# A change to a kernel

A Trainium2 kernel in raw Bass. Each change is traced through the code before it is run; then its result is given, and at the end why.

## The inputs

From the reference program:

~~~python
D_MODEL = 1024
BATCH = 1
SEQ = 512
DEPTH = 2
GRID_W = 64
CTX_LEN = 256
HEAD_DIM = 64
N_MIXERS = 4
GROUP_HEADS = D_MODEL // (N_MIXERS * HEAD_DIM)
GROUP_WIDTH = GROUP_HEADS * HEAD_DIM
KV_HEADS = GROUP_HEADS // 2
KV_WIDTH = KV_HEADS * HEAD_DIM
Q_BLOCK = 128
WINDOW = 128
ROPE_THETA = 10000.0
GLA_DK = HEAD_DIM // 2
GLA_KW = GROUP_HEADS * GLA_DK
GLA_GATE_RANK = 16
GLA_GATE_TAU = 16.0
GLA_CHUNK = 64
MLSTM_CHUNK = 64
D_FF = 4 * D_MODEL
N_MOD = 6
EPS = 1e-6
NEG = -1e30
IN_SPLITS = (GROUP_WIDTH, KV_WIDTH, KV_WIDTH,
             GROUP_WIDTH, KV_WIDTH, KV_WIDTH,
             GLA_KW, GLA_KW, GROUP_WIDTH, GROUP_WIDTH, 2 * GLA_GATE_RANK,
             GROUP_WIDTH, GROUP_WIDTH, GROUP_WIDTH, GROUP_WIDTH,
             2 * GROUP_HEADS, 2 * GROUP_HEADS)
IN_WIDTH = sum(IN_SPLITS)
kernel_name = 'hybrid_parallel_heads_dit_block'
_drawn_inputs = setup_inputs
def setup_inputs(seed: int = 0) -> dict:
    key = jax.random.key(seed)
    ks = jax.random.split(key, 24)
    f32 = jnp.float32
    nrm = lambda k, shape, s: jax.random.normal(k, shape, f32) * s
    D = D_MODEL
    return {
        'x': nrm(ks[0], (BATCH, SEQ, D), 1.0),
        'c': nrm(ks[1], (BATCH, D), 1.0),
        'ctx': nrm(ks[2], (BATCH, CTX_LEN, D), 1.0),
        'c_ctx': nrm(ks[3], (D,), 1.0),
        'w_mod': nrm(ks[4], (DEPTH, D, N_MOD * D), 0.5 * D ** -0.5),
        'b_mod': nrm(ks[5], (DEPTH, N_MOD * D), 0.02),
        'g_norm1': 1.0 + nrm(ks[6], (DEPTH, D), 0.02),
        'g_norm2': 1.0 + nrm(ks[7], (DEPTH, D), 0.02),
        'w_in': nrm(ks[8], (DEPTH, D, IN_WIDTH), D ** -0.5),
        'g_q_a': 1.0 + nrm(ks[9], (DEPTH, HEAD_DIM), 0.02),
        'g_k_a': 1.0 + nrm(ks[10], (DEPTH, HEAD_DIM), 0.02),
        'g_q_b': 1.0 + nrm(ks[11], (DEPTH, HEAD_DIM), 0.02),
        'g_k_b': 1.0 + nrm(ks[12], (DEPTH, HEAD_DIM), 0.02),
        'sink_b': nrm(ks[13], (DEPTH, GROUP_HEADS), 0.5),
        'w_gla_gate': nrm(ks[14], (DEPTH, 2, GLA_GATE_RANK, GLA_KW), GLA_GATE_RANK ** -0.5),
        'b_gla_gate': nrm(ks[15], (DEPTH, 2, GLA_KW), 0.1),
        'g_gla_out': 1.0 + nrm(ks[16], (DEPTH, HEAD_DIM), 0.02),
        'b_mlstm_i': nrm(ks[17], (DEPTH, 2, GROUP_HEADS), 0.1),
        'b_mlstm_f': 3.0 + nrm(ks[18], (DEPTH, 2, GROUP_HEADS), 0.5),
        'g_mlstm_out': 1.0 + nrm(ks[19], (DEPTH, HEAD_DIM), 0.02),
        'w_out': nrm(ks[20], (DEPTH, D, D), D ** -0.5),
        'w_mlp1': nrm(ks[21], (DEPTH, D, D_FF), D ** -0.5),
        'w_mlp2': nrm(ks[22], (DEPTH, D_FF, D), D_FF ** -0.5),
    }
def setup_inputs(seed=0):
    import zlib
    import numpy as np
    out = dict(_drawn_inputs(seed))
    spreads = {}
    factors = {'g_norm1': 6.718,
     'g_norm2': 4.381,
     'g_q_a': 8.0,
     'g_k_a': 8.0,
     'g_q_b': 8.0,
     'g_k_b': 8.0,
     'sink_b': 8.0,
     'b_gla_gate': 8.0,
     'g_gla_out': 8.0,
     'b_mlstm_i': 64.0,
     'g_mlstm_out': 64.0}
    for name, (base, spread) in spreads.items():
        noise = np.random.default_rng([zlib.crc32(name.encode()), seed]).standard_normal(out[name].shape)
        drawn = base * np.exp(spread * noise) if base else spread * noise
        out[name] = __import__('jax').numpy.asarray(drawn.astype(out[name].dtype))
    for name, factor in factors.items():
        out[name] = (out[name] * factor).astype(out[name].dtype)
    return out
~~~

## The kernel

This version passes the check below. Parts that the changes do not touch are left out, as marked.

~~~python
import numpy as np
import concourse.bass as bass
from concourse import mybir
F32 = mybir.dt.float32
F32R = mybir.dt.float32r
BF16 = mybir.dt.bfloat16
U8 = mybir.dt.uint8
ALU = mybir.AluOpType
ACT = mybir.ActivationFunctionType
AX_X = mybir.AxisListType.X
P = 128
D_MODEL = 1024
SEQ = 512
# ... lines 14 to 17 left out
HD = 64
KD = D_MODEL // P
TILES = T // P
LAT_TILES = SEQ // P
GLA_DK = 32
GATE_RANK = 16
GLA_TAU = 16.0
ROPE_THETA = 10000.0
EPS = 1e-6
BIG = 1e30
N_MOD = 6
WC = 256
MOD_SLOTS = N_MOD * D_MODEL // WC
IN_SLOTS = 12
OUT_SLOTS = D_MODEL // WC
QUARTERS = 4
BLOCKS = 4
PROJ = IN_SLOTS + OUT_SLOTS
LAYER_SLOTS = PROJ + QUARTERS * 2 * BLOCKS
PHASES = 14
FIRST_MODS = 8
FEATS = 13
G_OF = (0, 0, 1, 2, 2, 3)
MOD_AT = ((0, 0), (0, 1), (1, 0), (2, 0), (2, 1), (3, 0), (3, 1), (4, 0))
IN_MODS = len(MOD_AT)
OUT_MODS = (8, 0)
Q_MODS = 2
# ... lines 45 to 52 stand in the diff
B_TILES = ("21", "11", "12", "22")
Y_PHASES = (1, 2, 5)
FRESH = (0, 1, 2)
PAST_SUMS = (1, 4, 5)
LAST_OF_X = {8: (0, 0), 11: (1, 1), 12: (0, 1), 13: (1, 0)}
PREP_AT = 41
OUT_PARTS = ((0, 4), (4, 7), (7, 8))
LOW_PARTS = 4
KEEP_PARTS = 3
FEAT_OF = {(0, 0): 6, (0, 1): 7, (1, 0): 12, (3, 0): 10, (3, 1): 11, (4, 0): 8, (4, 1): 9,
           (6, 0): 0, (6, 1): 1, (7, 0): 2, (7, 1): 3, (8, 0): 4, (8, 1): 5}
GROUPS = [(s, m) for s in range(IN_SLOTS) for m in range(2) if (s, m) != (1, 1)]
VC_SLOT, VD_SLOT, VAB_SLOT, R_SLOT = 2, 5, 9, 10
LEVELS_AT = 22
IN_BANK = (4, 5, 6, 7, 6)
GATE_U = 4
Q_FEATS = (0, 1, 3, 4, 6, 8, 9)
ORDER = ((4, 5, 0, 1, 2, 3), (5, 4, 3, 2, 1, 0))
LEVELS = (64, 32, 16, 8, 4, 2, 1)
C_IDENT, C_BLOCK, C_SWAP = 0, P, 2 * P
C_COS = 3 * P
C_SIN = C_COS + SEQ
C_SEL = C_SIN + SEQ
C_HM = C_SEL + 8
C_KEEP = C_HM + 8
C_LEVEL = C_KEEP
C_LEFT = C_LEVEL + 8 * P
# ... lines 80 to 109 left out
def build(nc, x_in, ctx_in, w_big, w_mod, vecs, consts, gla_gate, rows, out):
    def place(name, off, shape, dt=F32):
        return nc.alloc_sbuf_tensor_at(name, [P] + list(shape), dt, offset=off)
# ... lines 113 to 121 left out
    raw = [keep(f"raw{r}", [KD, WC]) for r in range(2)]
# ... lines 123 to 166 left out
    TB = T * 4
    RH = cur[0]
    RS = RH + KD * TB
    RU = RS + KD * TB
    RV = RU + 16 * TB
    END = RV + 6 * 260 * 4 + 6 * 256 * 4 + 6 * 512 * 4
    assert END <= nc.sbuf_usable_end, (END, nc.sbuf_usable_end)
    h_hi = place("h_hi", RH, [KD, T], F32R)
    h_lo = place("h_lo", RS, [KD, T], F32R)
    yT_ab = place("yT_ab", RH, [4, T])
    y_d = place("y_d", RH + 4 * TB, [TILES, 256])
    SLOT = KD * WC * 4
    xin = [place(f"xin{j}", RU + j * D_MODEL * 4, [D_MODEL]) for j in range(TILES)]
    first_at = [RS, RS + 2 * SLOT, RU + 3 * SLOT, RU + 5 * SLOT, RS + SLOT, RH + 2 * SLOT, RU + 4 * SLOT, w_lo_at + SLOT]
    first_mod = [place(f"first_mod{j}", a, [KD, WC]) for j, a in enumerate(first_at)]
    cload = place("cload", RU, [C_ALL - C_KEEP])
    mod_b = place("mod_b", RU + SLOT, [KD, WC])
    vin = place("vin", RH, [P])
    vin1 = place("vin1", RH + P * 4, [P])
    mod_rows = place("mod_rows", RV + 6 * T * 4, [4 * WC])
    sqx = [place(f"sqx{j}", RV + j * D_MODEL * 4, [KD, P]) for j in range(2)]
    xout = place("xout", RH, [LAT_TILES, D_MODEL])
    tmp = [place(f"tmp{i}", RV + i * TB, [T]) for i in range(8)]
# ... lines 190 to 196 left out
    vd1 = place("vd1", RV, [TILES, 4, 65])
    sig_r = place("sig_r", SPARE, [3, 256])
    vc = place("vc", RV + 6 * 260 * 4, [TILES, 256])
    ro = place("ro", RV + 6 * 516 * 4, [TILES, 512])
    yT_hi = place("yT_hi", RU, [KD, T], F32R)
    yT_lo = place("yT_lo", RU + KD * TB, [KD, T], F32R)
    h_mlp = place("h_mlp", RH, [KD, T])
# ... lines 204 to 206 left out
    op_at = (RU + KD * TB, RU + KD * TB + 2 * OPB, RV + OPB)
    op_hi = [place(f"op_hi{r}", a, [4, HALF], F32R) for r, a in enumerate(op_at)]
    op_lo = [place(f"op_lo{r}", a + OPB, [4, HALF], F32R) for r, a in enumerate(op_at)]
    op_t = [place(f"op_t{r}", a + OPB, [4, HALF]) for r, a in enumerate(op_at)]
    t2b = place("t2b", RV, [4, HALF])
    row_cm = place("row_cm", RV + 3 * OPB, [D_MODEL])
    sqt = [hid[:, 2 * i:2 * i + 2, HALF:T] for i in range(2)]
    sqa = [hid[:, 2 * i:2 * i + 2, 0:HALF] for i in range(2)]
    raw_m = place("raw_m", RS, [KD, WC])
    raw21 = place("raw21", RS + SLOT, [KD, WC])
    raw22 = place("raw22", RS + 2 * SLOT, [KD, WC])
    mlp_raw = {"11": raw[0], "12": raw[1], "21": raw21, "22": raw22}
    HALF1 = SEQ // 2
    OPB1 = 4 * HALF1 * 4
    HB1 = KD * SEQ * 4
    h_mlp1 = place("h_mlp1", RH, [KD, SEQ])
    hid1 = place("hid1", RU, [KD, SEQ])
    hid_hi1 = place("hid_hi1", RU + HB1, [KD, SEQ], F32R)
    hid_lo1 = place("hid_lo1", RU + 2 * HB1, [KD, SEQ], F32R)
    op1_at = (RH + HB1, RS, RV + HB1)
    op_hi1 = [place(f"op_hi1{r}", a, [4, HALF1], F32R) for r, a in enumerate(op1_at)]
    op_lo1 = [place(f"op_lo1{r}", a + OPB1, [4, HALF1], F32R) for r, a in enumerate(op1_at)]
    op_t1 = [place(f"op_t1{r}", a + OPB1, [4, HALF1]) for r, a in enumerate(op1_at)]
    t2b1 = place("t2b1", RV, [4, HALF1])
# ... lines 231 to 237 left out
    prob = [place(f"prob{i}", RS + 6 * i * TB, [2, T]) for i in range(2)]
    probT = [place(f"probT{i}", RS + (2 + 2 * i) * TB, [12, P]) for i in range(2)]
# ... lines 240 to 244 left out
    ktc = [place(f"ktc{d}", RU + d * TB, [T]) for d in range(2)]
    r1 = place("r1", RU + 4 * TB, [T])
    r2 = place("r2", RU + 5 * TB, [T])
    lsf = place("lsf", SPARE, [T])
    bb = [place(f"bb{d}", RU + (6 + d) * TB, [T]) for d in range(2)]
    eqk = [place(f"eqk{b}", RV + 6 * 516 * 4 + b * 2 * TB, [2, T]) for b in range(2)]
    sacc = place("sacc", RX, [4, T])
    snap = place("snap", RX + 4 * TB, [2, TILES, 256])
    qe = [ft[6], ft[7]]
    qdb = place("qdb", RS, [4, T])
    ktd = place("ktd", RS + 4 * TB, [TILES, 256])
    o = RU
    wb = [place(f"wb{b}", o + b * 4096, [2, 4, P]) for b in range(2)]
    o += 8192
    vw = place("vw", o, [2, 4, 65])
    o += 2080
    t1 = place("t1", o, [2, 4, 65])
    t2 = place("t2", o + 2080, [2, 4, 65])
    hh = place("hh", o + 4160, [2, 4, 64])
    cst_d = place("cst_d", o + 6208, [2, 2, 2, 65])
    dd = place("dd", o + 8288, [2, 4])
    rd = place("rd", o + 8320, [2, 4])
    assert o + 8352 <= RU + 10 * TB
    sq_c = place("sq_c", RU + 8 * TB, [TILES, 256])
    sq_d = place("sq_d", RS, [TILES, 256])
    y_c = vc
    ps = nc.alloc_psum_tensor("ps", [P, 4096], F32)
# ... lines 272 to 279 stand in the diff
        return ps[:, b * 512 + a:b * 512 + a + n]
    def heads_of(nt):
        return ps[:, 2048:4096].rearrange("p (h c) -> p h c", h=4)[:, :, 0:nt * P]
    def pair(g, a=0, n=1024):
        return bank(2 * (g % 2), a, n)
    S = {}
    def sem(name):
        if name not in S:
            S[name] = nc.alloc_semaphore(name)
        return S[name]
    def tile_landed(name):
        return sem(f"tile_landed{('11', '12', '21', '22').index(name)}")
    def cols(j, n=1):
        return slice(j * P, (j + n) * P)
    def bc(ap, n):
        return ap.unsqueeze(2).to_broadcast([ap.shape[0], ap.shape[1], n])
    def in_mod(l, s, m):
        return FIRST_MODS + MOD_AT.index((s, m)) if l == 0 and (s, m) in MOD_AT else None
    def out_mod(l, k):
        return FIRST_MODS + IN_MODS + k
    MLP_MODS = FIRST_MODS + IN_MODS + OUT_MODS[0]
    MODS_1 = MLP_MODS + QUARTERS * Q_MODS
    assert 2 * (DEPTH * MOD_SLOTS - MODS_1) == ROWS
    MODS_L1 = MOD_SLOTS - 4
    def wide(t):
        return t[:].rearrange("p k m -> p (k m)").rearrange("p (k n) -> p k n", k=4)
    def chunk(t, c_):
# ... lines 307 to 313 left out
    def slot_landed(j):
        return sem(f"slot_landed{j}")
# ... lines 316 to 330 left out
    def key_span(m, j):
# ... lines 332 to 343 left out
        return lo, list(range(k0, k1 + 1)) + [4, 5], masks
# ... lines 345 to 383 left out
    def group_of(s, m):
        return GROUPS.index((s, m))
# ... lines 386 to 395 left out
        return tile[:, 0:n].rearrange("p (n w h) -> p n w h", w=2, h=LEVELS[li - 1])[:, :, hf, :]
    def level_ref(l, li, d):
        h = LEVELS[li - 1]
        at = level_half(bb[d], l, li, d)[:, :, h - 1 if d == 0 else 0]
        return bc(at, h)
    blk = nc.Block()
    with blk:
        @blk.sync
        def _(sp):
            sp.dma_start(vin[0:V_ALL, :], vecs[0:V_ALL, :]).then_inc(sem("c_landed"), 16)
            sp.dma_start(vin1[0:LV1, :], vecs[V_ALL:V_ALL + LV1, :]).then_inc(sem("c_landed"), 16)
            sp.dma_start(cst[:], consts[:, 0:C_KEEP]).then_inc(sem("c_landed"), 16)
            for j in range(TILES):
                src = x_in[cols(j), :] if j < LAT_TILES else ctx_in[cols(j - LAT_TILES), :]
                sp.dma_start(xin[j][:], src).then_inc(sem(f"tile_landed{j}"), 16)
            mods = Tally()
            los, sums, wts = Tally(), Tally(), Tally()
            def load_mod(idx, to=raw[1]):
                if mods.term is not None or mods.n > 0:
                    sp.wait_ge(sem("mod_summed"), mods.at(0))
                sp.dma_start(to[:], idx).then_inc(sem("mod_landed"), 16)
                mods.add()
            def load_w(idx, w):
                if w == PROJ:
                    sp.wait_ge(sem("mw_lo"), 2 * PHASES * (QUARTERS - 1) + 24)
                elif w > 0:
# ... lines 422 to 432 stand in the diff
                if isinstance(i, int):
                    src = wslot(n + 2 * BLOCKS * i)
                else:
                    src = w_big[bass.ds(i[0] * (2 * BLOCKS) + n + 2 * BLOCKS * i[1], 1)].rearrange(
                        "o p (k m) -> p (o k) m", k=KD)
                sp.dma_start(mlp_raw[name][:], src).then_inc(tile_landed(name), 16)
            def wslot(n):
                return w_big[n].rearrange("p (k m) -> p k m", k=KD)
            def mslot(n):
                return w_mod[n].rearrange("p (k m) -> p k m", k=KD)
            load_w(wslot(0), 0)
            for i in range(FIRST_MODS // 2):
                for j in (i, FIRST_MODS // 2 + i):
                    sp.dma_start(first_mod[j][:], mslot(j)).then_inc(slot_landed(j), 16)
            load_mod(mslot(FIRST_MODS))
            load_w(wslot(1), 1)
            sp.wait_ge(sem("x_trans"), TILES)
            sp.dma_start(mod_b[:], mslot(FIRST_MODS + 1)).then_inc(sem(f"tile_landed{TILES - 1}"), 16)
            mods.add()
            sp.dma_start(cload[:], consts[:, C_KEEP:C_ALL]).then_inc(sem("masks_landed"), 16)
            sp.wait_ge(sem("cs_ready"), 1)
            sp.dma_start(cs_row.rearrange("o (k p) -> p (o k)", p=P), cs[:, :, 0],
                         allow_slow_non_contiguous=True).then_inc(sem("row_landed"), 16)
            for l in range(DEPTH):
                sp.dma_start(rowc[:], rows[l:l + 1, :].to_broadcast([P, rows.shape[1]])).then_inc(sem("lay_landed"), 16)
                sp.dma_start(wg[:], gla_gate[l]).then_inc(sem("lay_landed"), 16)
                w0, d0 = l * PROJ, l * LAYER_SLOTS
                for s in range(IN_SLOTS):
                    for m in range(2):
# ... lines 462 to 470 stand in the diff
                        ks = slice(s * KD // KEEP_PARTS, (s + 1) * KD // KEEP_PARTS)
                        sp.dma_start(x_keep.rearrange("p (k t) -> p k t", k=KD)[:, ks, :],
                                     xT[:, ks, :]).then_inc(sem("x_kept"), 16)
                if l == 0:
                    load_mod(mslot(out_mod(l, 0)))
                sp.wait_ge(sem("qk_ready"), 6 * (l + 1))
                sp.wait_ge(sem("x_kept"), 16 * KEEP_PARTS * (l + 1))
                sp.dma_start(xT[:], x_keep.rearrange("p (k t) -> p k t", k=KD)).then_inc(sem("x_back"), 16)
                load_w(wslot(d0 + IN_SLOTS + 2), w0 + IN_SLOTS + 2)
                if l == 0:
                    load_mod(mslot(out_mod(l, 1)))
                load_w(wslot(d0 + IN_SLOTS + 3), w0 + IN_SLOTS + 3)
                if l == DEPTH - 1:
                    def load1(name, n, q):
                        sp.dma_start(mlp_raw[name][:], wslot(d0 + PROJ + 2 * BLOCKS * q + n)).then_inc(tile_landed(name), 16)
                    def block1(name, q):
                        load1(name, ("11", "12", "21", "22").index(name), q)
                    def op_store1(P_):
                        sp.wait_ge(sem("op_lo"), OP1 + 4 + P_)
                        for x, t in enumerate((op_hi1, op_lo1)):
                            sp.dma_start(op_cache1[P_, x].rearrange("p (k t) -> p k t", k=4),
                                         t[P_ % 3][:].bitcast(F32)).then_inc(slot_landed(P_ % 3), 16)
                    def op_load1(P_, q, q_before, P_before):
                        sp.wait_ge(sem("big_done"), big1(q_before, P_before, 1))
                        for x, t in enumerate((op_hi1, op_lo1)):
# ... lines 496 to 506 stand in the diff
                            if q == 0:
                                op_store1(P_)
                            elif P_ >= 3:
                                op_load1(P_, q, q, P_ - 3)
                        more = q + 1 < QUARTERS
                        for P_ in range(4):
                            operand1(P_)
                        sp.wait_ge(sem("mw_sum"), SUM1 + 8 * q + 4)
                        load1("21", BLOCKS, q)
                        operand1(4)
                        operand1(5)
                        if q > 0:
                            operand1(6)
                        sp.wait_ge(sem("mw_lo"), lo1(q, 4, 1))
                        load1("11", BLOCKS + 1, q)
                        if q == 0:
                            operand1(6)
                        sp.wait_ge(sem("mw_lo"), lo1(q, 5, 1))
                        load1("12", BLOCKS + 2, q)
                        if more:
                            op_load1(1, q + 1, q, 4)
                        sp.wait_ge(sem("mw_lo"), lo1(q, 6, 1))
                        load1("22", BLOCKS + 3, q)
                        if more:
                            op_load1(2, q + 1, q, 5)
                            op_load1(0, q + 1, q, 6)
                            for s, name in enumerate(B_TILES):
# ... lines 534 to 549 left out
                sp.wait_ge(sem("row_landed"), 16)
                sp.dma_start(row_cm[:], cs_row.to_broadcast([P, D_MODEL])).then_inc(sem("row_landed"), 16)
                bigs = Tally()
                bigs.n = slot_done(PROJ - 1)
                def mlp_loads(i, off, first, last):
                    def mod(j):
                        if i is None:
                            load_mod(mslot(MLP_MODS + Q_MODS * off + j), raw_m)
                        else:
                            load_mod(w_mod[bass.ds(i * Q_MODS + (MLP_MODS + Q_MODS * off + j), 1)]
# ... lines 560 to 562 left out
                    def op_store(P_):
                        sp.wait_ge(sem("op_lo"), 4 + P_)
                        for x, t in enumerate((op_hi, op_lo)):
                            sp.dma_start(op_cache[P_, x].rearrange("p (k t) -> p k t", k=4),
                                         t[buf(P_)][:].bitcast(F32)).then_inc(slot_landed(buf(P_)), 16)
                    def op_load(P_, ahead=0):
                        sp.wait_ge(sem("big_done"), bigs.at(2 * op_user_before(P_) + 2 + 2 * PHASES * ahead))
                        for x, t in enumerate((op_hi, op_lo)):
                            sp.dma_start(t[buf(P_)][:].bitcast(F32),
                                         op_cache[P_, x].rearrange("p (k t) -> p k t", k=4)).then_inc(slot_landed(buf(P_)), 16)
                    def row_pair(r, ahead=0):
                        n = MODS_1 + Q_ROWS // 2 * (off + ahead - 1) + r
                        if r > 0:
                            sp.wait_ge(sem("row_done"), rows_n.at(2 * r))
                        if i is None:
                            src = mslot(n)
                        else:
                            src = w_mod[bass.ds(i * (Q_ROWS // 2) + n, 1)].rearrange("o p (k m) -> p (o k) m", k=KD)
                        sp.dma_start(raw_m[:], src).then_inc(sem("row_landed"), 16)
# ... lines 582 to 607 left out
                    if not first:
                        sp.wait_ge(sem("row_done"), rows_n.at(Q_ROWS))
# ... lines 610 to 612 left out
                        sp.wait_ge(sem("mw_sum"), sums.at(8 + 4))
                        block("21", 1, 0)
                        sp.wait_ge(sem("mw_lo"), los.at(PHASES + 10))
                        block("11", 1, 0)
                        sp.wait_ge(sem("mw_lo"), los.at(PHASES + 12))
                        block("12", 1, 0)
                        op_load(0, 1)
                        sp.wait_ge(sem("mw_lo"), los.at(PHASES + 14))
                        block("22", 1, 0)
                        op_load(1, 1)
                        sp.wait_ge(sem("mod_summed"), mods.at(0))
                        row_pair(0, 1)
                        op_load(2, 1)
                    sums.add(16)
                    los.add(2 * PHASES)
                    bigs.add(2 * PHASES)
                    if not first:
                        rows_n.add(Q_ROWS)
                rows_n = Tally()
                looped = [(sums, 16), (los, 2 * PHASES), (mods, Q_MODS), (bigs, 2 * PHASES), (rows_n, Q_ROWS)]
                mlp_loads(None, 0, True, False)
                with sp.Fori(0, QUARTERS - 2) as i:
                    for t, per in looped:
                        t.enter(i, per)
                    mlp_loads(i, 1, False, False)
                for t, per in looped:
                    t.leave(QUARTERS - 2)
# ... lines 640 to 647 stand in the diff
                sp.wait_ge(sem(done), n)
                sp.dma_start(out.rearrange("(j p) c -> p j c", p=P)[:, :, k0 * P:k1 * P],
                             xout[:, :, k0 * P:k1 * P]).then_inc(sem("out_stored"), 16)
            sp.wait_ge(sem("out_stored"), 16 * len(OUT_PARTS))
        @blk.gpsimd
        def _(gp):
            def low(n, r):
                gp.wait_ge(sem("hi_ready"), n)
                for x in range(LOW_PARTS):
                    ks = slice(x * KD // LOW_PARTS, (x + 1) * KD // LOW_PARTS)
                    ins = nc.gpsimd.tensor_tensor(w_lo[r][:, ks, :], raw[0][:, ks, :],
                                                  w_hi[r][:, ks, :].bitcast(F32), ALU.subtract)
                ins.then_inc(sem("lo_ready"), 1)
            def lows(a, b):
                with gp.Fori(0, (b - a) // 2) as i:
                    low(i * 2 + (a + 1), 0)
                    low(i * 2 + (a + 2), 1)
            c = {}
            def T_(name):
                return c.setdefault(name, Tally())
            def gla_step(l, q):
                n = n_q(l)
                def exponents(li):
                    ek = eqk[li % 2][:, 1, :]
                    tt = nc.gpsimd.tensor_tensor
                    tt(level_half(ek, l, li, 0), level_ref(l, li, 0), level_half(bb[0], l, li, 0), ALU.subtract)
# ... lines 674 to 726 left out
        def _(act):
# ... lines 728 to 732 left out
            def split_hi(w, i=None):
# ... lines 734 to 745 left out
                nc.scalar.activation(w_hi[w % 2][:], raw[0][:], ACT.Copy).then_inc(sem("hi_ready"), 1)
# ... lines 747 to 775 left out
            def rstd(at, src):
                act.wait_ge(sem("ms_ready"), T_("ms").add())
                step(nc.scalar.activation(tmp[3][:, at], src, ACT.Ln, bias=eps[:, 0:1], scale=1.0 / D_MODEL))
                nc.scalar.activation(tmp[3][:, at], tmp[3][:, at], ACT.Exp, scale=-0.5).then_inc(sem("rstd_ready"), 1)
            def norm_mlp(l, n_t, high_w):
# ... lines 781 to 784 left out
                for th in range(2):
                    at = slice(th * h, (th + 1) * h)
                    step(nc.scalar.activation(tmp[3][:, at], bank(4, th * h, h), ACT.Ln, bias=eps[:, 0:1],
                                              scale=1.0 / D_MODEL))
# ... lines 789 to 967 left out
            def in_proj(l):
                scale = {6: GLA_DK ** -0.5, 10: HD ** -0.5, 11: HD ** -0.5}
                pending = None
                for s in range(IN_SLOTS):
                    for m in range(2):
# ... lines 973 to 976 left out
                        if s > 0 and in_mod(l, s, m) is not None:
                            pending = MOD_AT.index((s, m))
# ... lines 979 to 996 left out
            def attention(l):
# ... lines 998 to 1025 left out
                for u, (m, j, p) in enumerate(pairs):
# ... lines 1027 to 1103 left out
            def mlp_quarter1(q):
                def high_a1(P_):
                    if P_ >= 3:
                        act.wait_ge(sem("big_done"), big1(0, P_ - 3, 1))
                        act.wait_ge(slot_landed(P_ % 3), op_landed1(0, P_ - 3))
# ... lines 1109 to 1115 left out
                def past_sums1(P_, c_):
# ... lines 1117 to 1125 left out
                    else:
                        act.wait_ge(sem("hid_ev"), EV1 + 6 * q + 2 * PAST_SUMS.index(P_) + c_ + 1)
# ... lines 1128 to 1158 left out
            def mlp_quarter(l, n_t, first, last, norm_next=False):
                h = n_t // 2
                def high_a(P_):
# ... lines 1162 to 1164 left out
                    if first and 0 <= u < 7:
                        act.wait_ge(slot_landed(buf(u)), 16 + 32 * (u // 3 + 1))
# ... lines 1167 to 1181 left out
                def past_sums(P_, c_):
# ... lines 1183 to 1187 left out
                    elif P_ in (1, 4, 5, 6):
                        if P_ == 6:
                            act.wait_ge(sem("big_done"), big.at(2 * P_ + c_ + 1))
                        else:
                            act.wait_ge(sem("hid_ev"), hev.at(2 * PAST_SUMS.index(P_) + c_ + 1))
# ... lines 1193 to 1230 left out
            for l in range(DEPTH):
# ... lines 1232 to 1258 left out
                if l == DEPTH - 1:
# ... lines 1260 to 1262 left out
                    for i, (k0, k1) in enumerate(OUT_PARTS[:2]):
# ... lines 1264 to 1293 left out
        def _(dve):
# ... lines 1295 to 1332 left out
            sum_n = Tally()
            def mod_out(s, i=None, src=bank(6, 0, 4)):
                dve.wait_ge(sem("mod_used"), mod_n.at(FIRST_MODS + 1))
                mod_n.add()
                if i is None and s < MODS_L1:
                    a, b = modall[:, 4 * s:4 * s + 4], lvec(0, LV_BMOD + 2 * s, 2)
                elif i is None:
                    a, b = modall[:, 4 * s:4 * s + 4], vcol[1][:, 2 * (s - MODS_L1):2 * (s - MODS_L1) + 2]
                else:
                    a = modall[:, bass.ds(i * (4 * Q_MODS) + 4 * s, 4)]
                    b = vcol[1][:, bass.ds(i * (2 * Q_MODS) + 2 * (s - MODS_L1), 2)]
                v.tensor_tensor(a.rearrange("p (m c) -> p m c", c=2), src.rearrange("p (m c) -> p m c", c=2),
                                bc(b, 2), ALU.add).then_inc(sem("mod_out"), 1)
            def mod_copy(src=bank(7, 256, WC), ahead=1):
                dve.wait_ge(sem("mod_summed"), sum_n.at(ahead))
                dve.wait_ge(sem("mod_used"), sum_n.at(FIRST_MODS))
                v.tensor_copy(mod_part[:], src).then_inc(sem("mod_copied"), 1)
                sum_n.add()
            m_first = 2 * (MODS_1 - MOD_SLOTS)
            def row_sum(w, c_, m, i=None):
                at = 2 * (MOD_SLOTS * 2 + m)
                to = modall[:, at:at + 1] if i is None else modall[:, bass.ds(i * (2 * Q_ROWS) + at, 1)]
                v.scalar_tensor_tensor(w, w, 1.0, c_, ALU.mult, ALU.mult, accum_out=to).then_inc(sem("row_done"), 1)
            def row_bias(a, b):
                dve.wait_ge(sem("row_done"), b)
                at = modt[1][:].rearrange("p (m c) -> p m c", c=2)[:, m_first + a:m_first + b, 0]
                step(v.tensor_tensor(at, at, lvec(1, LV_BMOD + m_first + a, b - a), ALU.add))
# ... lines 1360 to 1371 stand in the diff
                                ALU.add).then_inc(sem("acc_added"), 1)
            def low_w0():
                dve.wait_ge(sem("hi_ready"), 1)
                v.tensor_tensor(w_lo[0][:], raw[0][:], w_hi[0][:].bitcast(F32), ALU.subtract).then_inc(sem("lo_ready"), 1)
            def add_square(k, n_t):
                if k > 0:
                    dve.wait_ge(sem("sq_ready"), T_("sq").n + k + 1)
                    if k >= 2:
                        dve.wait_ge(sem("acc_added"), T_("acc").n + k - 1)
                    v.tensor_tensor(tmp[2][:, 0:n_t], tmp[0][:, 0:n_t] if k == 1 else tmp[2][:, 0:n_t],
                                    tmp[k % 2][:, 0:n_t], ALU.add).then_inc(sem("acc_added"), 1)
                if k == KD - 1:
                    T_("sq").add(KD)
                    T_("acc").add(KD - 1)
            def norm(l, which, n_t):
                mt = modt[l][:].rearrange("p (m c) -> p m c", c=2)
                m0 = 8 if which == 1 else 32
                first = l == 0 and which == 1
                def first_rows(j):
                    dve.wait_ge(sem("mod_used"), 2 * j + 2)
                    v.tensor_copy(mod_rows[:, j % 2 * 512:j % 2 * 512 + 512], bank(7)).then_inc(sem("mod_rows_ready"), 1)
                def first_gain(j):
                    dve.wait_ge(sem("mod_cols"), j + 1)
                    for m in (2 * j, FIRST_MODS + 2 * j):
                        ins = v.tensor_tensor(mt[:, m:m + 2, :], bank(6, 2 * m, 4).rearrange("p (m c) -> p m c", c=2),
                                              bc(lvec(0, LV_BMOD + m, 2), 2), ALU.add)
                    step(ins)
# ... lines 1399 to 1477 left out
            def gla_step(l, q):
# ... lines 1479 to 1523 left out
                elif 0 <= x < 16:
# ... lines 1525 to 1531 left out
                    if x == 3:
                        dve.wait_ge(sem("snap_ready"), 5 * (l + 1))
                        st = snap[:].rearrange("p d j (h c) -> p (d j) h c", c=64)
                        mask = hm8[:, 0:4].unsqueeze(1).unsqueeze(3).to_broadcast([P, 2 * TILES, 4, 64])
# ... lines 1536 to 1559 left out
            def gate_gain(l, which):
                nj = n_q(l) // P
                half = ro[:, 0:nj, which * 256:(which + 1) * 256]
                gain = rowc[:, 4 + 256 * which:260 + 256 * which].unsqueeze(1).to_broadcast([P, nj, 256])
# ... lines 1564 to 1587 left out
            def merge(l, li, hf):
# ... lines 1589 to 1594 left out
                v.copy_predicated(
                    sacc[:, :, j0 * P:(j0 + nt) * P].rearrange("p h (t c) -> p h t c", c=P),
                    lmask[:, li, :].unsqueeze(1).unsqueeze(1).to_broadcast([P, 4, nt, P]),
                    heads_of(nt).rearrange("p h (t c) -> p h t c", c=P)).then_inc(sem("lev_merged"), 1)
            def scans(d):
                one = ones[:, 0:1].to_broadcast([P, P])
# ... lines 1601 to 1612 left out
            def mlstm_gates(l, part):
# ... lines 1614 to 1626 left out
                elif part == 1:
# ... lines 1628 to 1630 left out
                    one = ones[64:68, 0:1].to_broadcast([4, P])
                    one1 = ones[96:100, 0:1].to_broadcast([4, P])
# ... lines 1633 to 1885 left out
            def t_sum1(n):
                if n != 2:
                    P_ = {1: 2, 3: 4, 4: 6}[n]
                    to = op_t1[P_ % 3][:]
                    if P_ >= 3:
                        dve.wait_ge(sem("big_done"), big1(0, P_ - 3, 1))
                        dve.wait_ge(slot_landed(P_ % 3), op_landed1(0, P_ - 3))
# ... lines 1893 to 1909 left out
            def s2_s4_1(q, c_):
# ... lines 1911 to 1913 left out
                v.tensor_tensor(s2, chunk(raw22, c_), chunk(raw[0], c_), ALU.subtract).then_inc(sem("mw_sum"), 1)
                dve.wait_ge(sem("mw_sum"), SUM1 + 8 * q + (5, 7)[c_])
                dve.wait_ge(sem("mw_lo"), lo1(q, 1, c_))
                at = chunk(raw[1], c_)
                v.tensor_tensor(at, at, s2, ALU.subtract).then_inc(sem("mw_sum"), 1)
            def s3_1(q, c_):
# ... lines 1920 to 1923 left out
                at = chunk(raw[0], c_)
# ... lines 1925 to 1983 left out
            def s3(n, c_):
                dve.wait_ge(tile_landed("21"), land.at(16 * (n + 1)))
                dve.wait_ge(sem("mw_lo"), los.at(PHASES * n + c_ + 1))
                at = chunk(raw[0], c_)
                v.tensor_tensor(at, at, chunk(raw21, c_), ALU.subtract).then_inc(sem("mw_sum"), 1)
            def t_sum(l, n_t, part, n, first):
# ... lines 1990 to 1992 left out
                if n != 2:
# ... lines 1994 to 1997 left out
                    if first and 0 <= u < 7:
                        dve.wait_ge(slot_landed(buf(u)), 16 + 32 * (u // 3 + 1))
# ... lines 2000 to 2041 left out
            def mlp_quarter(l, n_t, i, first, last, norm_next=False):
# ... lines 2043 to 2064 left out
                def s2_s4(part, c_):
# ... lines 2066 to 2068 left out
                    v.tensor_tensor(s2, chunk(raw22, c_), chunk(raw[0], c_), ALU.subtract).then_inc(sem("mw_sum"), 1)
                    dve.wait_ge(sem("mw_sum"), sums.at(8 * part + (5, 7)[c_]))
                    dve.wait_ge(sem("mw_lo"), los.at(PHASES * part + 2 + c_ + 1))
                    at = chunk(raw[1], c_)
# ... lines 2073 to 2085 left out
                def row_pair(r):
                    dve.wait_ge(sem("row_landed"), rowl.at(16 * (r + 1)))
                    for x in range(2):
                        m = m_first + 2 * r + x
                        if last:
                            row_sum(row_m[:, x, :], row_cm[:], m + Q_ROWS * (QUARTERS - 2))
                        else:
                            row_sum(row_m[:, x, :], row_cm[:], m, i)
                rows = bank(7, 0, WC)
                for P_ in range(PHASES):
# ... lines 2096 to 2135 left out
                    if not first and P_ in ROW_SLOTS:
                        row_pair(ROW_SLOTS.index(P_))
# ... lines 2138 to 2142 left out
                        s2_s4(part, 0)
                evict(13, 1)
                mod_result(1)
                if norm_next:
                    add_sq(7, 0, 0)
                    add_sq(8, 0, 1)
                    T_("sq").add(8)
                    T_("acc").add(6)
            for l in range(DEPTH):
                n_t = T if l == 0 else SEQ
                if l == 0:
                    for j in range(TILES):
                        tile_sum(j)
                    T_("sq").add(TILES)
                    T_("acc").add(TILES)
                norm(l, 1, T)
                in_proj(l)
                attention(l)
                stage_end()
                mlstm(l)
                stage_end()
                finish(l)
                dve.wait_ge(sem("x_back"), 16 * (l + 1))
                for k in range(2 * OUT_SLOTS):
                    if 2 <= k < OUT_MODS[l] + 2:
                        mod_copy()
                    if k == 0:
# ... lines 2170 to 2175 stand in the diff
                        for c_ in range(2):
                            if l == 0:
                                low_w(0, c_)
                                s3(0, c_)
                            else:
                                low_w1(0, 0, c_)
                                s3_1(0, c_)
                if l == 0:
                    mod_copy()
                if l == DEPTH - 1:
                    def low_second1():
                        low_a1(1)
                        low_w1(0, 1, 0)
                        low_w1(0, 1, 1)
                    ophi.n = OP1
                    norm_mlp(l, n_t, low_second1)
                    s1_1(0, 0)
                    s1_1(0, 1)
                    t_sum1(1)
                    low_w1(0, 2, 0)
                    low_w1(0, 2, 1)
                    t_sum1(2)
                    low_a1(2)
                    for q in range(QUARTERS):
                        mlp_quarter1(q)
                    continue
                def low_second():
# ... lines 2203 to 2241 left out
        def _(pe):
# ... lines 2243 to 2268 left out
            def first_rows(j):
                for x in range(2):
                    at = j + x * FIRST_MODS // 2
                    pe.wait_ge(slot_landed(at), 16)
# ... lines 2273 to 2281 left out
            def mod_rows_sum(at=7 * 512 + 256, src=raw[1]):
# ... lines 2283 to 2295 left out
            def feature_pair(g, r, mov, n_ts, ready, with_mods=False):
                for k in range(KD):
# ... lines 2298 to 2309 left out
                    for m in range(2):
                        spans = [(0, SEQ)] + ([(SEQ, T)] if n_ts[m] == T else [])
                        for q, (w, hl) in enumerate(passes(r)):
# ... lines 2313 to 2317 left out
            def feature_group(g, r, m, mov, n_t, ready=None, step=None):
                spans = [(0, SEQ)] + ([(SEQ, T)] if n_t == T else [])
                for k in range(KD):
                    if ready is not None:
                        pe.wait_ge(ready[0], ready[1] + k + 1)
                    for q, (w, hl) in enumerate(passes(r)):
# ... lines 2324 to 2332 left out
            def norm_sum(n_t, acc=tmp[2], n=KD - 1):
                pe.wait_ge(sem("acc_added"), T_("acc").add(n))
                all_ones = ones[:, 0:1].to_broadcast([P, P])
# ... lines 2336 to 2339 left out
            def gate_columns(l, q):
# ... lines 2341 to 2347 left out
                if q == 1:
                    for d in range(2):
                        for p_ in range(2):
                            for hf in range(2):
                                h = 4 * d + 2 * p_ + hf
                                a = 5 * 512 + 256 + (2 * d + p_) * TILES
                                ins = mm(ps[64 * hf:64 * hf + 64, a:a + TILES], sel[:, h:h + 1].to_broadcast([P, 64]),
# ... lines 2355 to 2454 left out
            def in_proj(l):
                h0 = T_("h").n
                pending = False
                for s in range(IN_SLOTS):
                    r = wts.n % 2
                    for m in range(2):
# ... lines 2461 to 2481 left out
                        else:
                            j0, n = token_tiles(l, s, m)
                            for j in range(j0, j0 + n):
                                for k in range(KD):
                                    for q, (w, hl) in enumerate(passes(r)):
# ... lines 2487 to 2494 left out
            def attention(l):
# ... lines 2496 to 2501 left out
                def scores(u):
# ... lines 2503 to 2506 left out
                    if masks:
                        for hb in range(2):
                            if u >= 1:
                                pe.wait_ge(sem("exp_done"), e0 + 2 * u - 1 + hb)
                            for x_, (mk, at) in enumerate(masks):
# ... lines 2512 to 2546 left out
                def values(u):
                    m, j, p = pairs[u]
                    _, keys, _ = key_span(m, j)
                    n_lat = len(keys) - 2
                    if n_lat:
                        pe.wait_ge(sem("ea_ready"), T_("ea").add())
                        pe.wait_ge(sem("eb_ready"), T_("eb").add())
                    pe.wait_ge(sem("ec_ready"), ec0 + u + 1)
                    if p == 0 and u >= 2:
                        pe.wait_ge(sem("yab_ready"), y0 + u // 2)
                    for t, kt in enumerate(keys):
                        at = (t, 8 + t) if t < n_lat else (4 + t - n_lat, 6 + t - n_lat)
                        for hb in range(2):
                            ins = mm(ps[64 * hb:64 * hb + 64, 7 * 512 + p * P:7 * 512 + p * P + P],
                                     v_ab[:, kt, m * P + 64 * hb:m * P + 64 * hb + 64], probT[u % 2][:, at[hb], :],
                                     start=(t == 0), stop=(t == len(keys) - 1))
                    ins.then_inc(sem("pv_done"), 1)
                    if p == 1:
                        jp = u // 2 % 2
                        pe.wait_ge(sem("rs_ready"), T_("rs").add())
                        for p_ in range(2):
                            for hb in range(2):
                                at = 7 * 512 + 256 + p_ * P
                                ins = mm(ps[64 * hb:64 * hb + 64, at:at + P],
                                         rs[:, jp, 2 * p_ + hb:2 * p_ + hb + 1].to_broadcast([P, 64]), ident,
                                         start=True, stop=True)
                        ins.then_inc(sem("bc_done"), 1)
                scores(0)
                for u in range(n):
                    if u + 1 < n:
                        scores(u + 1)
                    if u >= 1:
                        values(u - 1)
                    transposes(u)
                values(n - 1)
                T_("exp").add(2 * n), T_("yab").add(n // 2), T_("ec").add(n)
            def mlstm(l):
# ... lines 2584 to 2593 left out
                for s in range(TILES):
# ... lines 2595 to 2598 left out
                    for d in outs:
                        j = ORDER[d][s]
                        mk = (p_after, p_before)[d]
                        mm(bank(d), ident_b[:], mk[:].unsqueeze(1).to_broadcast([P, 4, P]), start=True, stop=False)
                        for h in range(4):
                            ins = mm(bank(d, h * P, P), sel[:, 4 * d + h:4 * d + h + 1].to_broadcast([P, P]),
# ... lines 2605 to 2649 left out
            def out_proj(l, n_t):
# ... lines 2651 to 2653 left out
                for s in range(OUT_SLOTS):
                    r = wts.n % 2
                    pe.wait_ge(sem("lo_ready"), wts.add())
                    if s == 0:
                        for k in range(KD):
# ... lines 2659 to 2665 left out
                            for m in range(2):
                                for q, (w, hl) in enumerate(passes(r)):
# ... lines 2668 to 2695 left out
            def mlp_quarter1(q):
                def product1(P_):
# ... lines 2698 to 2701 left out
                    def term(g, k):
                        for x, (w, hl) in enumerate(w3):
# ... lines 2704 to 2707 left out
                    for c_ in range(2):
# ... lines 2709 to 2722 left out
                        else:
                            if q == 0:
                                pe.wait_ge(sem("op_lo"), OP1 + 4 + P_)
                            else:
                                pe.wait_ge(slot_landed(ra), op_landed1(q, P_))
# ... lines 2728 to 2731 left out
                def part_group(s, m, kh):
# ... lines 2733 to 2735 left out
                    for k in range(4 * kh, 4 * kh + 4):
# ... lines 2737 to 2740 left out
                        for x, (w, hl) in enumerate(passes(r)):
# ... lines 2742 to 2765 left out
            def product(P_, n_t, first):
# ... lines 2767 to 2771 left out
                def term(g, k):
                    for q, (w, hl) in enumerate(w3):
# ... lines 2774 to 2777 left out
                for c_ in range(2):
# ... lines 2779 to 2796 left out
                    else:
                        if first or P_ >= 7:
                            pe.wait_ge(sem("op_lo"), oplo.at(4 + P_ if first else P_ - 6))
                        else:
                            pe.wait_ge(slot_landed(ra), opl[ra].at(32 * (P_ // 3 + 1)))
# ... lines 2802 to 2819 left out
            def half_sum(th):
                pe.wait_ge(sem("acc_added"), T_("acc").add(4 if th == 1 else 2))
                all_ones = ones[:, 0:1].to_broadcast([P, P])
# ... lines 2823 to 2875 left out
def _mod_slots(w):
    n = 2 * D_MODEL
    rows = w[:, n:].T.reshape(-1, 2, P, D_MODEL).transpose(0, 2, 1, 3)
    return np.concatenate([_slots(w[:, :n]), rows.reshape(-1, P, 2 * D_MODEL)])
def _blocks(w):
    h = D_MODEL // 2
# ... lines 2882 to 2887 left out
    at, c = {}, 0
    for n, w in names:
        at[n] = np.arange(c, c + w)
# ... lines 2891 to 2903 left out
def _out_rows():
    pairs = [np.arange(256 * m + 64 * h, 256 * m + 64 * h + 64) for m in range(2) for h in (0, 2, 1, 3)]
    return np.concatenate(pairs + [np.arange(512, D_MODEL)])
def _constants():
# ... lines 2908 to 2933 left out
    for i, h in enumerate(LEVELS):
# ... lines 2935 to 2939 left out
def kernel(**inputs):
# ... lines 2941 to 2945 left out
    for l in range(DEPTH):
        mods.append(_slots(a["w_mod"][l]) if l == 0 else _mod_slots(a["w_mod"][l]))
        w_in = np.zeros((D_MODEL, len(cols_)), a["w_in"].dtype)
# ... lines 2949 to 2951 left out
        for q in range(QUARTERS):
            w = D_MODEL
# ... lines 2954 to 2974 left out
    out = nc.dram_tensor("out", (SEQ, D_MODEL), F32, kind="ExternalOutput").ap()
# ... lines 2976 to 2978 left out
~~~

## The check

Each version is built for the chip and then run in the instruction-level simulator with its race detector on. The run must end, and the outputs must be finite and agree with the reference within bounds. A version can fail by a data race, a semaphore race, a deadlock, NaN or inf, wrong values, a read of memory that it has not written, or a refusal by the build. The simulator fills memory that was never written with NaN and refuses most reads of bytes that still belong to an earlier tile. The race detector takes semaphore waits and drains, with what follows from them, as order. Queue order serves between TensorE's matmuls and transposes, except in the row-tile case below; on another engine it does not order a compute instruction's write after an earlier compute instruction's read, whatever the distance. It also counts as data races, when nothing orders them, two engines on one PSUM bank and 32-partition quadrant, reads included; two matmuls from different row tiles of one tiling mode into one bank and quadrant; and two Pool instructions in which different Q7 cores both read or both write the same 16 partitions, the cores being counted from each operand's start partition. A wait on an engine's compute instruction covers its earlier compute instructions. Most reads of SBUF or PSUM bytes last written under another tensor's name are refused, padding included.

## Change 1, to the kernel above

~~~diff
--- before.py
+++ after.py
@@ -45,8 +45,9 @@
 Q_ROWS = 8
 M_ROWS = Q_ROWS * (QUARTERS - 1)
 ROW_SLOTS = (0, 2, 4, 5)
-ROW_AT = (4, 8, 17, 21, 25, 29, 33, 37)
-ROWS = M_ROWS + len(ROW_AT)
+LAST_ROWS = 8
+ROWS_BEHIND = {3: (0, 1), 4: (2, 3, 4), 6: (5, 6, 7)}
+ROWS = M_ROWS + LAST_ROWS
 A_PHASES = 7
 B_SLOTS = 4
 Q1_STEPS = 2 * A_PHASES + 2 * B_SLOTS
@@ -272,8 +273,9 @@
     x_keep = nc.dram_tensor("x_keep", (P, KD * T), F32).ap()
     row_m = raw_m[:].rearrange("p k m -> p (k m)").rearrange("p (x k) -> p x k", x=2)
     cs_row = nc.dram_tensor("cs_row", (1, D_MODEL), F32).ap()
-    row_w = raw[1][:].rearrange("p k m -> p (k m)")[:, 0:D_MODEL]
-    row_c = raw[1][:].rearrange("p k m -> p (k m)")[:, D_MODEL:2 * D_MODEL]
+    rows_at = [RH + i * D_MODEL * 4 for i in range(6)] + [RS + i * D_MODEL * 4 for i in range(2)]
+    last_row = [place(f"last_row{i}", a, [D_MODEL]) for i, a in enumerate(rows_at)]
+    row_c = place("row_c", RV + HB1, [D_MODEL])
     op_cache = nc.dram_tensor("op_cache", (7, 2, P, 4 * HALF), F32).ap()
     op_cache1 = nc.dram_tensor("op_cache1", (7, 2, P, 4 * HALF1), F32).ap()
     def bank(b, a=0, n=512):
@@ -422,11 +424,6 @@
                     sp.wait_ge(sem("lo_ready"), w)
                 sp.dma_start(raw[0][:], idx).then_inc(landed(w)[0], 16)
                 wts.add()
-            def load_row(i):
-                if i > M_ROWS:
-                    sp.wait_ge(sem("row_done"), i)
-                at = i % 2 * D_MODEL
-                sp.dma_start(row_w, w_mod[MODS_1 + i // 2][:, at:at + D_MODEL]).then_inc(sem("row_landed"), 16)
             def load_block(name, i, part):
                 b = ("11", "12", "21", "22").index(name)
                 n = PROJ + part * BLOCKS + b
@@ -462,9 +459,6 @@
                         if in_mod(l, s + 1, m) is not None:
                             load_mod(mslot(in_mod(l, s + 1, m)))
                     load_w(wslot(d0 + s + 2), w0 + s + 2)
-                    for i, q in enumerate(ROW_AT):
-                        if l == 1 and i > 0 and (q - 1) // 4 == s:
-                            load_row(M_ROWS + i)
                     if s == 0:
                         sp.wait_ge(sem("t_ready"), KD + 3 * KD * l)
                     if s < KEEP_PARTS:
@@ -496,11 +490,15 @@
                             sp.dma_start(t[P_ % 3][:].bitcast(F32),
                                          op_cache1[P_, x].rearrange("p (k t) -> p k t", k=4)).then_inc(slot_landed(P_ % 3), 16)
                     sp.wait_ge(sem("big_done"), slot_done(w0 + IN_SLOTS))
+                    sp.dma_start(row_c[:], cs_row.to_broadcast([P, D_MODEL])).then_inc(sem("row_landed"), 16)
+                    for i in range(LAST_ROWS):
+                        at = i % 2 * D_MODEL
+                        sp.dma_start(last_row[i][:], w_mod[MODS_1 + (M_ROWS + i) // 2][:, at:at + D_MODEL]).then_inc(
+                            sem("row_landed"), 16)
                     block1("21", 0)
                     block1("22", 0)
                     sp.wait_ge(sem("lo_ready"), 2 * PROJ)
                     block1("11", 0)
-                    sp.wait_ge(sem("row_done"), ROWS)
                     block1("12", 0)
                     for q in range(QUARTERS):
                         def operand1(P_):
@@ -640,8 +638,6 @@
                 mlp_loads(None, QUARTERS - 1, False, True)
                 load_w(wslot(LAYER_SLOTS), PROJ)
                 sp.wait_ge(sem("mw_lo"), 2 * PHASES * (QUARTERS - 1) + 26)
-                sp.dma_start(row_c, cs_row.to_broadcast([P, D_MODEL])).then_inc(sem("row_landed"), 16)
-                load_row(M_ROWS)
                 load_w(wslot(LAYER_SLOTS + 1), PROJ + 1)
                 sp.wait_ge(sem("x_done"), 8 + 14 * QUARTERS)
             for (done, n), (k0, k1) in zip((("out_ready", 4), ("out_ready", 8), ("out_last", 2)), OUT_PARTS):
@@ -1360,12 +1356,14 @@
             def row_at(l, q):
                 if l == 1 and q == 1:
                     row_bias(0, M_ROWS)
-                if l == 1 and q in ROW_AT:
-                    i = ROW_AT.index(q)
+            def rows_behind(l, k):
+                if l == 0 or k not in ROWS_BEHIND:
+                    return
+                for i in ROWS_BEHIND[k]:
                     dve.wait_ge(sem("row_landed"), 16 * (2 + M_ROWS // 2 + 1 + i + 1))
-                    row_sum(row_w, row_c, m_first + M_ROWS + i)
-                    if i == len(ROW_AT) - 1:
-                        row_bias(M_ROWS, ROWS)
+                    row_sum(last_row[i][:], row_c[:], m_first + M_ROWS + i)
+                if k == 6:
+                    row_bias(M_ROWS, ROWS)
             def tile_sum(j):
                 dve.wait_ge(sem("sq_ready"), j + 1)
                 v.tensor_reduce(tmp[4][:, cols(j)], sqx[j % 2][:].rearrange("p k t -> p t k"), AX_X,
@@ -2170,6 +2168,7 @@
                         dve.wait_ge(sem("mod_out"), mod_n.at(1))
                     residual(l, n_t, k, 16)
                     add_square(k, n_t)
+                    rows_behind(l, k)
                     if 2 <= k < OUT_MODS[l] + 2:
                         mod_out(out_mod(l, k - 2))
                     if k == 6:
~~~

### Trace

1. Hunks in order.
 - Constants: `ROW_AT` goes; `LAST_ROWS = 8` and `ROWS_BEHIND = {3: (0, 1), 4: (2, 3, 4), 6: (5, 6, 7)}` arrive; `ROWS` is 24 + 8 = 32 before and after.
 - Buffers: `row_w` and `row_c` inside `raw[1]` go. `last_row[0..5]` are placed at RH, `last_row[6..7]` at RS, `row_c` at RV + HB1, 4096 bytes each.
 - `load_row` and its `row_done` wait go.
 - The `ROW_AT` loads during the layer 1 input projection go.
 - After `big_done`, SP issues `row_c` and eight `last_row` DMAs, all on `row_landed`. The wait on `row_done` before `block1("12", 0)` goes.
 - The old `row_c` load and `load_row(M_ROWS)` at the layer change go.
 - DVE: the row sums move from `row_at` to `rows_behind(l, k)`.
 - DVE output projection: `rows_behind(l, k)` follows `add_square`.

2. Sizes and operands. T is 768, since TILES = T // P and `LAT_TILES` is 4 with six entries in `ORDER`; TB is 3072 bytes. RH to RS is 8 * 3072 = 24576 bytes, exactly six rows of 4096. The two rows at RS end at RS + 8192 = RS + SLOT, where `raw21` starts. `row_c` spans RV + 16384 to RV + 20480. RV's region, by END, is 6240 + 6144 + 12288 = 24672 bytes, so it fits. Every operand of `scalar_tensor_tensor` is F32 in SBUF from partition 0, with the accumulator into `modall` as before. Nothing here asks for a refusal.

3. Do the new destinations still hold live data when SP fills them? SP first executes `sp.wait_ge(sem("big_done"), slot_done(w0 + IN_SLOTS))`, so the first output projection slot has finished on PE. That matmul reads `yT_hi` and `yT_lo` at RU, built earlier from `yT_ab`, `y_d` (RH), `sq_d` (RS) and `ro` (RV + 12384 onward, which overlaps `row_c`). Their readers feed the matmul operands that this slot needs. The exact reader lines are left out, but the dependency runs through the matmul's own inputs. `raw21` at RS + 8192 was already filled behind this same wait.

4. Does anything in the output projection write `row_c`? `add_square` uses `tmp[0]`, `tmp[1]`, `tmp[2]`, which end at RV + 9216. `rstd` uses `tmp[3]`, ending at RV + 12288. `row_c` begins at RV + 16384, so these are apart. `op_hi1[2]` sits at RV + HB1 = `row_c`, but it is filled for product 2, after `norm_mlp`, which follows every row sum on DVE. `h_mlp1` over `last_row[0..3]` and `op_hi1[0]` over rows 4 and 5 come out of the norm as well, and the norm needs the final `add_square(7)` and the `modall` values that `row_bias(M_ROWS, ROWS)` makes after its `row_done` wait for 32.

5. The removed `row_done` wait guarded `raw[1]`, because `row_w` and `row_c` lived there and `block1("12", 0)` overwrites it. No row read touches `raw[1]` any more. The last layer 0 use is covered by the `mw_lo` wait for 2 * 14 * 3 + 26 = 110, which stays at the layer change and used to be the guard for the removed `row_c` load into the same bytes. That removal closes.

6. Totals of `row_landed`. The `cs_row` store gives 16, `row_cm` gives 32, and the twelve row pairs for `M_ROWS` = 24 bring it to 14 * 16 = 224. `row_c` brings it to 240 and `last_row[i]` to 240 + 16 * (i + 1). DVE's wait is `16 * (2 + M_ROWS // 2 + 1 + i + 1)`: 256 for i = 0, 272 for i = 1, 320 for i = 4, 368 for i = 7. The final total is 240 + 128 = 368, so no wait starves. Neither is there a cycle: SP's waits before issuing, the last of them on `big_done` for slot 0, need nothing that DVE does at k = 3 or later, while DVE first needs the rows at k = 3.

7. Does each intermediate value name a particular DMA? SP's lines are
 `sp.dma_start(row_c[:], cs_row...).then_inc(sem("row_landed"), 16)` and then, in `for i in range(LAST_ROWS)`, `sp.dma_start(last_row[i][:], ...).then_inc(sem("row_landed"), 16)`. There is no wait between the nine DMAs. All can be in flight together, and each posts its count as up to sixteen separate +1 writes from engines that finish on their own. At k = 3, i = 0, DVE waits for 256, i.e. 32 increments above 224. Those 32 ought to be all of `row_c` and `last_row[0]`, yet increments from `last_row[1]` to `last_row[7]` count equally. For example 15 from `row_c`, 15 from row 0 and 2 from row 1 also reach 256, with a share of `row_c` and of row 0 still missing.

8. Is there some order that saves step 7? The Trainium skill's DMA page says that two in-flight DMAs sharing one semaphore let the wait for the earlier one pass before it has fully landed, and asks for one semaphore per in-flight slot. Issue on one SP queue gives no completion order between engines. The wait for i = 1 (272) has the same defect with six more rows outstanding, and so do 288, 304, 320 at k = 4 and 336, 352 at k = 6. Only 368, for i = 7, takes every increment, but by then rows 0 to 6 have been read. The `big_done` values that DVE meets at k = 3 come from PE matmuls on other weights and say nothing of row DMAs.

9. Was this protected in the earlier code? `load_row` had `if i > M_ROWS: sp.wait_ge(sem("row_done"), i)`, so row i was issued only after row i − 1 had been summed. `row_c` and the first row were together in flight, but DVE's first wait of 256 then needed both in full. The diff removes that serialisation and keeps the per-row thresholds. Elsewhere overlapping loads have their own names, `tile_landed{j}` and `slot_landed{j}`, or are awaited at the full sum, as with `out_stored`.

10. Remaining places. `rows_behind` returns for l = 0. In layer 1 the indices are (0,1), (2,3,4), (5,6,7), each once, and `row_bias(M_ROWS, ROWS)` follows at k = 6 with all 32 sums done. `row_at` at q = 1 keeps `row_bias(0, M_ROWS)`. `mod_n` and `wts` are untouched.

11. Weighing. The space, lifetimes, counts and arithmetic hold on the printed lines. The fault is the set of intermediate waits on `row_landed` at 256 to 320, which increments of different unordered DMAs can meet. It stands on every schedule as a matter of ordering. The possible stale read of `last_row[0]` or `row_c` follows from the same wait and would be a data race, ranked behind it. The forecast is a semaphore race on `row_landed`, met at DVE's k = 3 wait in layer 1.

Verdict before the run: it fails with a semaphore race (chance of passing: 8 in 100).

### Result

The version failed with a semaphore race.

~~~text
SemaphoreRace: DVE (I-6650) waits for semaphore $121 row_landed >= 256, which can be met by SP (I-653) (incremented it to 240), SP (I-654) (incremented it to 256) and also by SP (I-660) (incremented it to 352), SP (I-661) (incremented it to 368): on hardware the wait may pass after either.
~~~

## Trying a fix

Step 7 found this fault. DVE's wait for 256 expects SP's I-653 (`row_c`, 240) and I-654 (`last_row[0]`, 256), but I-660 and I-661 (`last_row[6]` and `last_row[7]`, 352 and 368) can fill it. Each row wait must count all nine loads: 368.

~~~diff
--- before.py
+++ after.py
@@ -1361,5 +1361,5 @@
                     return
                 for i in ROWS_BEHIND[k]:
-                    dve.wait_ge(sem("row_landed"), 16 * (2 + M_ROWS // 2 + 1 + i + 1))
+                    dve.wait_ge(sem("row_landed"), 16 * (2 + M_ROWS // 2 + 1 + LAST_ROWS))
                     row_sum(last_row[i][:], row_c[:], m_first + M_ROWS + i)
                 if k == 6:
~~~

Every row wait now asks for 16 * (2 + 12 + 1 + 8) = 368, the final total, so no increment is left over to fill it early. SP issues all nine loads before any wait that follows the one on slot 0, so k = 3 cannot deadlock. No space changes. What remains is a lifetime fault that the first message hid: left-out code may still use RH, RS or RV + HB1 when the loads start. That seems less likely than a pass. Chance of passing: 83 in 100.

The patched version passed the check.

The run confirms that waiting for 368 closes the race with the placements unchanged; the patched version was not run on a chip. The patch cures the fault but adds more order than needed: the sums at k = 3 now wait for all eight rows, so DVE's work that follows in its queue can no longer run while the later rows are still landing. "Each row wait must count all nine loads" is false: a semaphore for each group of `ROWS_BEHIND`, with `row_c` counted in the first group, would also do.

## Why change 1 failed

The deciding rule is in the Trainium skill's DMA page: a DMA's 16 is a set of increments from engines that finish independently, so a count below the total of the DMAs in flight that share a semaphore does not tell which of them landed. Before the change, `load_row` waited for `row_done` before each row after the first.

On a chip. A chip could be harmed too: the page reports stale partitions on trn2 from this pattern.

The trace in hindsight. Steps 7 and 8 decided it, and for the right cause; their counts recount correctly.

Step 4 is false in "`op_hi1[0]` over rows 4 and 5": OPB1 is 4 * 256 * 4 = 4096, so `op_hi1[0]` covers row 4 and `op_lo1[0]` row 5. It is also false that the norm needs the values of `row_bias(M_ROWS, ROWS)`: `m_first` is 2 * (32 - 24) = 16, so these are columns 40 to 47, while the MLP norm's gain is at 32 to 39. The order stands without that need, since `row_bias` waits for `row_done` 32 at k = 6, before DVE's norm.

Step 3 rested on left-out lines for the readers of the old tiles. The patched version keeps the same placements and issues the loads at the same point, and it passed, which settles that doubt for the checker.

To carry over. When a change issues several loads together that used to be paced by a consumer's semaphore, check every wait below the final total on their shared semaphore: the final total of all the loads is a cure, and so is one semaphore per group, awaited at the group's full count, or pacing that issues a later load only after the wait for the earlier ones has passed.
